# A change to a kernel

A Trainium2 kernel in raw Bass. Each change is traced through the code before it is run; then its result is given, and at the end why.

## The inputs

From the reference program:

~~~python
D_MODEL = 1024
BATCH = 1
SEQ = 256
DEPTH = 2
MEM_TOKENS = 256
GRID_W = 64
A_HEADS = 4
A_HEAD_DIM = D_MODEL // 8
A_WIDTH = A_HEADS * A_HEAD_DIM
A_CONV = 5
A_CHUNK = 128
B_HEADS = 8
B_HEAD_DIM = D_MODEL // 16
B_WIDTH = B_HEADS * B_HEAD_DIM
NA_ROWS = 8
NA_COLS = 16
C_HEADS = 8
C_HEAD_DIM = D_MODEL // 16
C_WIDTH = C_HEADS * 2 * C_HEAD_DIM
Q_BLOCK = 128
X_HEADS = 4
X_HEAD_DIM = D_MODEL // X_HEADS
FFN_HIDDEN = -(-8 * D_MODEL // (3 * 256)) * 256
ROPE_THETA = 10000.0
LN_EPS = 1e-5
DEEPNORM_ALPHA = (2 * DEPTH) ** 0.25
DEEPNORM_BETA = (8 * DEPTH) ** -0.25
N_EVEN = (DEPTH + 1) // 2
N_ODD = DEPTH // 2
EVEN_IN = 4 * A_WIDTH + 4 * A_HEADS + 3 * B_WIDTH
STATE_NEG = -1e30
MEM_LEN = 256
BLOCK_Q = 128
H_A = 8
DH_A = 64
DC_A = 128
H_IDX = 8
DH_IDX = 64
TOPK_MAX = 256
H_SB = 8
DH_SB = 64
C_CONV = 512
CONV_W = 3
W_A = H_A * DH_A
W_SB = H_SB * DH_SB
W_BRANCH = 512
N_BRANCH = 3
H_X = 4
DH_X = 128
D_FF = 2816
N_BUCKETS = 32
MAX_DISTANCE = 128
N_LN = 4
def setup_inputs(seed=0):
    out = dict(first_inputs(seed))
    for name, value in second_inputs(seed + 1).items():
        if name != "x":
            out[name + "_2"] = value
    return out
def setup_inputs(seed=0):
    import zlib
    import numpy as np
    out = dict(_drawn_inputs(seed))
    spreads = {}
    factors = {'even_rpb': 8.0,
     'odd_lambda': 6.864,
     'odd_subln_g': 7.336,
     'b_gate_2': 8.0,
     'kv_norm_g_2': 8.0,
     'rel_bias_2': 8.0}
    for name, (base, spread) in spreads.items():
        noise = np.random.default_rng([zlib.crc32(name.encode()), seed]).standard_normal(out[name].shape)
        drawn = base * np.exp(spread * noise) if base else spread * noise
        out[name] = __import__('jax').numpy.asarray(drawn.astype(out[name].dtype))
    for name, factor in factors.items():
        out[name] = (out[name] * factor).astype(out[name].dtype)
    return out
~~~

## The kernel

This version passes the check below. Parts that the changes do not touch are left out, as marked.

~~~python
from contextlib import ExitStack
import numpy as np
import concourse.bass as bass
from concourse import mybir
F32 = mybir.dt.float32
F32R = mybir.dt.float32r
ALU = mybir.AluOpType
ACT = mybir.ActivationFunctionType
AX = mybir.AxisListType.X
P = 128
D = 1024
KC = D // P
S = 256
TB = S // P
TILE = 2048
# ... lines 16 to 21 stand in the diff
LAM_INIT = 0.8 - 0.6 * float(np.exp(-0.3))
TOPK = 64
FOUND = -3e38
BUCKETS = 32
ROWS = {"even_conv_w": 0, "b_gate_2": 40, "conv_w_2": 88, "kv_norm_g_2": 112, "odd_subln_g": 114}
N_ROWS = 115
CONST = {}
# ... lines 29 to 40 left out
    qc, kc = (i % 64)[:, None], (np.arange(S) % 64)[None, :]
# ... lines 42 to 70 left out
def program(nc, ctx, A, out, LAST=14):
    def sb(name, shape, dt=F32, on=None):
        return (on or ctx).enter_context(nc.sbuf_tensor(name, shape, dt))
    def sem(name):
# ... lines 75 to 84 stand in the diff
    st.close()
    oh = sb("oh", [P, KC, S], F32R)
    ol = sb("ol", [P, KC, S], F32R)
    raw = sb("raw", [P, RAW, TILE])
    wh = sb("wh", [P, PARTS, TILE], F32R)
    wl = sb("wl", [P, PARTS, TILE], F32R)
    gb = sb("gb", [P, 2, D])
    ident = sb("ident", [P, P])
    ones = sb("ones", [P, P])
    st = ExitStack()
# ... lines 95 to 104 left out
    nmax = sb("nmax", [P, 2, 4])
# ... lines 106 to 123 stand in the diff
    qkT = sb("qkT", [P, KC, S], F32, st)
# ... lines 125 to 139 left out
    boneh = sb("boneh", [P, 512], F32, st)
    brel0 = sb("brel0", [BUCKETS, 8], F32, st)
    rpad = sb("rpad", [64, 2, 7, P], F32, st)
    st.close()
    st = ExitStack()
# ... lines 145 to 147 left out
    st = ExitStack()
# ... lines 149 to 152 left out
    dv = sb("dv", [P, TB, D], F32, st)
# ... lines 154 to 159 left out
    st = ExitStack()
# ... lines 161 to 164 left out
    ikT = sb("ikT", [P, S], F32, st)
    ckn = sb("ckn", [P, TB, P], F32, st)
    ckT = sb("ckT", [P, S], F32, st)
    iw = sb("iw", [P, TB, 8], F32, st)
# ... lines 169 to 171 left out
    vs = sb("vs", [P, TB, 512], F32, st)
    top8 = sb("top8", [P, 8], F32, st)
    selm = sb("selm", [P, TB, S], F32, st)
# ... lines 175 to 185 left out
    qsT = z[:, 0, :].rearrange("p (c s) -> p c s", c=4)
# ... lines 187 to 192 stand in the diff
    bank_free = [sem(f"bank_free{b}") for b in range(8)]
# ... lines 194 to 196 left out
    def sig(name):
        if name not in named:
# ... lines 199 to 207 stand in the diff
    turn = {"acc": 0, "work": 0}
    halves = {}
    def result(name):
        b, n, _, _ = where[name]
        return ps[b], b, n
    SUB = []
    for layer in range(2):
        for kind in (("even", "odd")[layer], "cross", "ffn"):
            SUB.append((kind, 1, layer, 0))
    for layer in range(2):
        for kind, which in (("ffn", 0), ("merge", 0), ("cross", 0), ("ffn", 1)):
# ... lines 219 to 225 left out
    def ffn_weights(block_no, layer, which):
        if block_no == 1:
            return A["ffn_w_gu"][layer], A["ffn_w_down"][layer]
        return A["ffn_w_in_2"][layer, which], A["ffn_w_out_2"][layer, which]
    def norm_of(j):
        kind, blk, layer, which = SUB[j]
# ... lines 232 to 239 left out
    def cross_after(j):
        return j + 1 < LAST and SUB[j + 1][0] == "cross"
    def part_of(n, low):
# ... lines 243 to 251 stand in the diff
        b, _, _, freed = where[half_names[n - 1]] if in_banks[n - 1] else (None,) * 4
        if in_banks[n - 1]:
            eng.wait_ge(bank_free[b], freed)
# ... lines 255 to 258 left out
    def _(pe):
        owed = [0]
        counted = [0]
        def mm(o, a, b, start, stop, full=None, transpose=False):
# ... lines 263 to 269 stand in the diff
                counted[0] += owed[0]
                owed[0] = 0
        def take(name, ring="work", frees=1):
            b = turn[ring] % 4 + (4 if ring == "work" else 0)
            turn[ring] += 1
            if given[b]:
                pe.wait_ge(bank_free[b], given[b])
            given[b] += frees
            uses[b] += 1
            assert name not in where, name
            where[name] = [b, uses[b], 0, given[b]]
            return ps[b]
# ... lines 282 to 299 stand in the diff
            mm(o, ah, bh, False, last, full)
        def parts(name, in_bank=True):
            halves[name] = len(halves)
            half_names.append(name)
            copies.append((copies[-1] if copies else 0) + (not in_bank))
            in_banks.append(in_bank)
        def await_parts(n=None):
            await_halves(pe, len(halves) if n is None else n)
        def proj_T(name, pieces, nk, sh, sl, k0=0, ring="work", frees=1):
            h, l = weights(pieces, nk)
            o = take(name, ring, frees)
            for m in range(2):
                for k in range(nk):
                    c = slice(m * P, m * P + P)
                    three(o[:, m * S:m * S + S], h[:, k, c], l[:, k, c], sh[:, k0 + k, :], sl[:, k0 + k, :],
                          k == 0, k == nk - 1, name if m == 1 and k == nk - 1 else None)
            owed[0] += 1
        def proj_N(names, W, c0, width, k_total, sh, sl, steps=None, ring="work"):
# ... lines 318 to 332 left out
        def to_T(name, src, ring="work"):
# ... lines 334 to 337 left out
        def x_to_T(i, blocks=range(TB)):
# ... lines 339 to 353 left out
        def y_tile(j, W, half, k0, kc):
# ... lines 355 to 368 stand in the diff
        def y_step(j, W, half, k0, kc, sh, sl):
# ... lines 370 to 373 left out
        def out_proj(j, W, kc, sh, sl, need=None, steps=None):
# ... lines 375 to 402 stand in the diff
            tok = slice(t * P, t * P + P)
            width = h.shape[-1]
# ... lines 405 to 446 stand in the diff
            proj_T(("bgate", l_, n, i), [A["w_mix_in_2"][l_][:, c0:c0 + S]], KC, xh, xl)
        def conv_tile(l_, i):
            what, c0 = (("cc", 3272), ("ch", 3784), ("cb", 2760))[i % 3]
# ... lines 450 to 456 left out
        def cross_kv(j):
            _, blk, layer, _ = SUB[j]
            _, _, wkv, _, c = cross_of(blk, layer)
            await_parts()
            for n in range(2 * c):
                proj_T(("xk", j, n), [wkv[:, n * S:n * S + S]], KC, mh, ml)
            for half in range(c):
                for k0 in (0, 4):
                    if k0 and half == c - 1:
# ... lines 466 to 471 stand in the diff
            o = take(name)
# ... lines 473 to 476 left out
        def cross(j):
            _, blk, layer, _ = SUB[j]
            _, wq, _, wo, c = cross_of(blk, layer)
            await_parts()
# ... lines 481 to 486 left out
            for t in range(4 + 3):
# ... lines 488 to 499 left out
                if c == 2 and t == 5:
                    await_parts(base + 2)
# ... lines 502 to 513 left out
            out_proj(j, wo, 4 * c, oh, ol, steps=steps[c - 1:], need=lambda k: await_parts(base + k // c))
        def ffn(j):
# ... lines 516 to 534 stand in the diff
            h, l = weights([W[:, 2048:2064]], KC)
            o = take("gates")
            for t in range(TB):
                for k in range(KC):
                    tok = slice(t * P, t * P + P)
# ... lines 540 to 542 left out
            for n in range(4):
                proj_T(("aqk", n), [W[:, n * S:n * S + S]], KC, xh, xl)
                if n == 0:
                    pe.wait_ge(sig("rows_loaded"), 16 * 5)
                    o = take("cols")
# ... lines 548 to 557 stand in the diff
                proj_T(("bq", n), [W[:, 2064 + n * S:2064 + n * S + S]], KC, xh, xl)
# ... lines 559 to 655 left out
        def heads_out(name, u, v_of, p_of, ring="acc"):
# ... lines 657 to 662 left out
        def odd(j):
# ... lines 664 to 690 left out
            for t in range(8 + 3):
# ... lines 692 to 709 left out
                if t >= 3:
                    u = t - 3
                    await_read(("T", unit[0] + u), ("dv", 0, u // 4), ("dv", 1, u // 4))
# ... lines 713 to 720 left out
            await_parts()
# ... lines 722 to 725 left out
            await_parts()
            out_proj(j, wo, KC, oh, ol, steps=[(0, 4), (1, 4)])
# ... lines 728 to 747 stand in the diff
                mm(o[:, t * P:t * P + P], ckn[:, t, :], ident[:, :], True, True, ("ckT", l_) if t == 1 else None,
                   transpose=True)
            await_read(("ik", l_), ("iq", l_, 0), ("iq", l_, 1))
# ... lines 751 to 762 left out
            await_read(*[(what, l_, n) for what in ("qs", "ks") for n in range(2)])
            pe.wait_ge(sig("merge_loaded"), 32 * (l_ + 1))
            for pair in range(4 + 1):
# ... lines 766 to 771 left out
                if pair:
                    await_read(("vs", l_, 0), ("vs", l_, 1))
# ... lines 774 to 826 left out
            for n in range(4):
                for pos, i in enumerate(BRANCHES):
                    if 3 * n + pos >= 8:
                        gate_tile(l_, 3 * n + pos)
                    if n == 0:
                        await_parts(base if i == 0 else stick_parts)
# ... lines 833 to 835 left out
            await_parts(base + 2)
            y_step(j, wo, 0, 0, KC, oh, ol)
            y_step(j, wo, 1, 0, KC, oh, ol)
            await_parts()
# ... lines 840 to 846 left out
        for j, (kind, _, _, _) in enumerate(SUB[:LAST]):
            program_of[kind](j)
    raw_done = []
    for n, (pieces, _, _, _, _) in enumerate(weight_tiles):
        raw_done.append(16 * len(pieces) + (raw_done[n - RAW] if n >= RAW else 0))
    def raw_tile(n):
        _, nk, w, _, _ = weight_tiles[n]
        return raw[:, n % RAW, 0:nk * w]
    @block.scalar
    def _(act):
# ... lines 857 to 860 left out
        def split_to(n):
            while tile[0] <= min(n, len(weight_tiles) - 1):
# ... lines 863 to 874 stand in the diff
            act.wait_ge(bank_full[b], n)
            return ps[b]
        def await_read(name):
            act.wait_ge(bank_free[where[name][0]], where[name][3])
        def free(name, ins):
            ins.then_inc(bank_free[where[name][0]], 1)
# ... lines 881 to 884 left out
        def high(name, dst, src):
            assert halves[name] == high_no[0], name
            high_no[0] += 1
            act.activation(dst, src, ACT.Copy).then_inc(sig("part_high"), 1)
        def wait(name, n):
            act.wait_ge(sig(name), n)
        def quad(ap):
            return ap.rearrange("p (c s) -> p c s", c=4)
        def two(ap):
            return ap.rearrange("p (c s) -> p c s", c=2)
# ... lines 895 to 907 stand in the diff
                    x_to_T(j + 1, [t])
        def out_proj(j):
            if cross_after(j):
                for t in range(TB):
                    for half in range(2):
                        name = ("memT", j + 1, t, half)
                        high(name, mh[:, half * 4:half * 4 + 4, t * P:t * P + P], quad(get(name)[:, :]))
            norm(j)
            if cross_after(j):
                c = cross_of(SUB[j + 1][1], 0)[4]
                for n in range(2 * c):
                    name = ("xk", j + 1, n)
                    o = get(name)
                    free(name, act.activation(xk[:, 2 * n:2 * n + 2, :], two(o[:, :]), ACT.Copy))
                x_to_T(j + 1)
        def exps(g, src, dst, k0=0):
# ... lines 924 to 932 left out
        def softmax(n_units, biased, after, beside=None):
            for t in range(n_units + 3):
# ... lines 935 to 938 left out
# ... lines 939 to 945 stand in the diff
# ... lines 946 to 975 left out
        def ffn(j):
# ... lines 977 to 995 stand in the diff
# ... lines 996 to 998 left out
                free(("aqk", n),
                       act.activation(cpad[:, 2 * n:2 * n + 2, 2:2 + S], two(o[:, :]), ACT.Copy))
# ... lines 1001 to 1009 stand in the diff
# ... lines 1010 to 1019 left out
            act.activation(qkT[:, :, :], qkT[:, :, :], ACT.Silu).then_inc(sig("silu_done"), 1)
# ... lines 1021 to 1038 left out
            for t in range(TB):
                for d in range(2):
                    name = ("ST", d, t)
                    o = get(name)
                    free(name, act.activation(smT[:, d, t, :, :], quad(o[:, :]), ACT.Copy))
# ... lines 1044 to 1050 stand in the diff
                if u % 2:
# ... lines 1052 to 1091 left out
                        free(("S", g, c), exps(g, src, (prob, logit)[t % 2][:, c, :], k0=2 * c))
# ... lines 1093 to 1137 left out
        def merge(j):
            l_ = SUB[j][2]
# ... lines 1140 to 1151 stand in the diff
                    wait("scored", 8 * l_ + u - 1)
# ... lines 1153 to 1219 left out
        for j, (kind, _, _, _) in enumerate(SUB[:LAST]):
            program_of[kind](j)
    @block.vector
    def _(dve):
# ... lines 1224 to 1228 left out
        def split_to(n):
            while tile[0] <= min(n, len(weight_tiles) - 1):
                t = tile[0]
# ... lines 1232 to 1244 stand in the diff
            dve.wait_ge(bank_full[b], n)
            return ps[b]
        def free(name, ins):
            ins.then_inc(bank_free[where[name][0]], 1)
        def await_read(name):
            dve.wait_ge(bank_free[where[name][0]], where[name][3])
        def wait(name, n):
            dve.wait_ge(sig(name), n)
# ... lines 1253 to 1256 left out
        def low(name, dst, src, hi, from_bank=True):
            assert halves[name] == low_no[0], name
            low_no[0] += 1
            wait("part_high", low_no[0])
            assert in_banks[low_no[0] - 1] == from_bank, name
            ins = dve.tensor_tensor(dst, src, hi.bitcast(F32), ALU.subtract)
            if from_bank:
                free(name, ins)
            else:
                ins.then_inc(sig("part_low"), 1)
# ... lines 1267 to 1270 left out
        def two(ap):
            return ap.rearrange("p (c s) -> p c s", c=2)
        def along(v, n):
            return v.unsqueeze(2).broadcast_to([P, v.shape[1], n])
        def x_to_T(i, blocks=range(TB)):
# ... lines 1276 to 1282 stand in the diff
            _, _, c = norm_of(j)
# ... lines 1284 to 1292 stand in the diff
            by_block = not cross_after(j) and SUB[j][0] != "ffn"
# ... lines 1294 to 1351 left out
                free(("S", g), dve.tensor_tensor(logit[:, g % 2, :], o[:, :], bias_of(g), ALU.add))
# ... lines 1353 to 1366 left out
        def cross(j):
            c = cross_of(SUB[j][1], 0)[4]
            base = unit[0]
            def after(u):
                name = ("O", base + u)
# ... lines 1372 to 1399 stand in the diff
# ... lines 1400 to 1663 left out
        def merge(j):
            l_ = SUB[j][2]
# ... lines 1666 to 1672 stand in the diff
                o = get(name)
# ... lines 1674 to 1678 left out
            link(dve.reciprocal(cks[:, 0:2], cks[:, 2:4]))
# ... lines 1680 to 1697 stand in the diff
                    ins = dve.scalar_tensor_tensor(score[:, tb, :], prob[:, u % 2, tb * S:tb * S + S],
# ... lines 1699 to 1701 left out
            def choose(tb):
# ... lines 1703 to 1706 left out
                link(dve.tensor_scalar(selm[:, tb, :], score[:, tb, :], FOUND / 3, NEG, ALU.is_ge, ALU.mult))
# ... lines 1708 to 1714 stand in the diff
# ... lines 1715 to 1787 left out
        for j, (kind, _, _, _) in enumerate(SUB[:LAST]):
            program_of[kind](j)
    @block.gpsimd
    def _(pool):
# ... lines 1792 to 1795 left out
        def await_read(name):
            pool.wait_ge(bank_free[where[name][0]], where[name][3])
# ... lines 1798 to 1820 left out
        def even(j):
# ... lines 1822 to 1838 left out
            for pair in range(4):
# ... lines 1840 to 1844 left out
                pool.dma_start(rpb_d[:, pair * 14 * P:(pair + 1) * 14 * P],
# ... lines 1846 to 1854 stand in the diff
# ... lines 1855 to 1859 left out
            for u in range(2, 8):
# ... lines 1861 to 1863 left out
# ... lines 1864 to 1869 stand in the diff
            b, n, _, _ = where[("dv", 1, 0)]
# ... lines 1871 to 1875 left out
# ... lines 1876 to 1882 stand in the diff
            pool.dma_start(uk[:, :, :], A["w_uk_2"][l_].rearrange("(a b) d c -> (b d) a c", b=2))\
                .then_inc(sig("latent_weights"), 16)
            pool.dma_start(uv[:, :, :], A["w_uv_2"][l_].rearrange("h c d -> c h d")).then_inc(sig("latent_weights"), 16)
            pool.memset(zc[:, :, 0:2], 0.0).then_inc(sig("zc_pads"), 1)
            pool.wait_ge(sig("distances_stored"), 16)
# ... lines 1888 to 1924 left out
        for j, (kind, _, _, _) in enumerate(SUB[:LAST]):
# ... lines 1926 to 1930 left out
        c0 = CONST["ident"][0]
        sp.dma_start(ident[:, :], A["consts"][:, c0:c0 + P]).then_inc(sig("ident_loaded"), 16)
        sp.dma_start(x[:, :, :], A["x"][0].rearrange("(t p) d -> p t d", p=P)).then_inc(sig("x_loaded"), 16)
        for t, (pieces, nk, w, _, _) in enumerate(weight_tiles):
# ... lines 1935 to 1961 left out
~~~

## The check

Each version is built for the chip and then run in the instruction-level simulator with its race detector on. The run must end, and the outputs must be finite and agree with the reference within bounds. A version can fail by a data race, a semaphore race, a deadlock, NaN or inf, wrong values, a read of memory that it has not written, or a refusal by the build. The simulator fills memory that was never written with NaN and refuses most reads of bytes that still belong to an earlier tile.

## Change 1, to the kernel above

~~~diff
--- before.py
+++ after.py
@@ -16,6 +16,7 @@
 RAW, PARTS = 3, 3
 FFN = 2816
 HC = FFN // P
+PAIRS = (HC - 4) // 2
 ALPHA = 4.0 ** 0.25
 EPS = 1e-5
 NEG = -1e30
@@ -75,10 +76,12 @@
         return ctx.enter_context(nc.semaphore(name))
     x = sb("x", [P, TB, D])
     z = sb("z", [P, TB, D])
+    sb("gap_xh", [P, 112])
     xh = sb("xh", [P, KC, S], F32R)
     xl = sb("xl", [P, KC, S], F32R)
+    sb("gap_oh", [P, 16])
     st = ExitStack()
-    btab = sb("btab", [P, 8, 512], F32, st)
+    btab = sb("btab", [8, 512], F32, st)
     st.close()
     st = ExitStack()
     gs = sb("gs", [P, 8, 512], F32, st)
@@ -106,18 +109,28 @@
     psum_e = sb("psum_e", [P, 2, 4])
     rden = sb("rden", [P, 2, 4])
     st = ExitStack()
+    sb("gap_hh", [P, 48], F32, st)
     hh = sb("hh", [P, HC, S], F32R, st)
     hl = sb("hl", [P, HC, S], F32R, st)
     gate_s = sb("gate_s", [P, 2, 512], F32, st)
     hid = sb("hid", [P, 2, 512], F32, st)
     st.close()
     st = ExitStack()
+    sb("gap_mh", [P, 32], F32, st)
     mh = sb("mh", [P, KC, S], F32R, st)
     ml = sb("ml", [P, KC, S], F32R, st)
     mem_n = sb("mem_n", [P, TB, D], F32, st)
     xq = sb("xq", [P, KC, S], F32, st)
     xk = sb("xk", [P, KC, S], F32, st)
     xv = sb("xv", [P, TB, D], F32, st)
+    st.close()
+    st = ExitStack()
+    sb("gap_em", [P, 32], F32, st)
+    em_h = sb("em_h", [P, TILE], F32R, st)
+    em_l = sb("em_l", [P, TILE], F32R, st)
+    en_h = sb("en_h", [P, TILE], F32R, st)
+    sb("gap_en", [P, 3 * 2048 + 1040], F32, st)
+    en_l = sb("en_l", [P, TILE], F32R, st)
     st.close()
     st = ExitStack()
     ec = sb("ec", [P, 768], F32, st)
@@ -187,6 +200,7 @@
     ksT = z[:, 1, :].rearrange("p (c s) -> p c s", c=4)
     smT = z[:, :, :].rearrange("p a (b h l) -> p a b h l", b=2, h=4)
     rpb_d = nc.dram_tensor("rpb_rows", [64, 8 * 7 * P], F32, kind="Internal").ap()
+    row_d = nc.dram_tensor("bias_row", [8, 512], F32, kind="Internal").ap()
     bias_d = nc.dram_tensor("bias_rows", [P, 8 * 512], F32, kind="Internal").ap()
     ps = [ctx.enter_context(nc.psum_tensor(f"bank{b}", [P, 512], F32)) for b in range(8)]
     bank_full = [sem(f"bank_full{b}") for b in range(8)]
@@ -199,9 +213,9 @@
             named[name] = sem(name)
         return named[name]
     weight_tiles = []
-    held_by = {}
-    ring_tiles = [0]
-    entry_first, entry_tiles = {}, {}
+    ring = []
+    free_after = {}
+    entry_last = {}
     where = {}
     uses = [0] * 8
     given = [0] * 8
@@ -243,9 +257,17 @@
         _, nk, w, slot, _ = weight_tiles[n]
         if slot == "front":
             return (front_h, front_l)[low][:, 0:nk * w]
+        if slot == "side":
+            return (oh, ol)[low][:, :, :].rearrange("p k s -> p (k s)")[:, 0:nk * w]
         if slot == "back":
             return (hh, hl)[low][:, 0:KC, :].rearrange("p k s -> p (k s)")[:, 0:nk * w]
+        if slot == "mem":
+            return (em_h, em_l)[low][:, 0:nk * w]
+        if slot == "note":
+            return (en_h, en_l)[low][:, 0:nk * w]
         return (wh, wl)[low][:, slot, 0:nk * w]
+    def ring_tile(r):
+        return ring[min(r, len(ring) - 1)]
     half_names, copies, in_banks, mem_start = [], [], [], {}
     def await_halves(eng, n):
         eng.wait_ge(sig("part_high"), n)
@@ -263,7 +285,7 @@
             ins = pe.transpose(o, a, b) if transpose else pe.matmul(o, a, b, start=start, stop=stop)
             if full is not None:
                 bank = where[full][0]
-                where[full][2] = min(len(weight_tiles) - 1, counted[0])
+                where[full][2] = min(len(ring) - 1, counted[0])
                 ins.then_inc(bank_full[bank], 1)
             elif owed[0]:
                 ins.then_inc(sig("weights_used"), owed[0])
@@ -282,18 +304,25 @@
         def await_read(*names):
             for name in names:
                 pe.wait_ge(bank_free[where[name][0]], where[name][3])
-        def weights(pieces, nk, slot=None):
+        def order(pieces, nk, slot=None):
             n = len(weight_tiles)
             w = sum(piece.shape[-1] for piece in pieces)
             if slot is None:
-                slot = ring_tiles[0] % PARTS
-                ring_tiles[0] += 1
-            weight_tiles.append((pieces, nk, w, slot, held_by.get(slot)))
-            held_by[slot] = n
+                before = len(ring) - PARTS + 1
+                slot = len(ring) % PARTS
+                ring.append(n)
+            else:
+                before = free_after.get(slot, 0)
+            weight_tiles.append((pieces, nk, w, slot, before))
+            return n
+        def arrived(n):
+            _, nk, _, _, _ = weight_tiles[n]
             pe.wait_ge(sig("w_high"), n + 1)
             pe.wait_ge(sig("w_low"), n + 1)
             return (part_of(n, 0).rearrange("p (k c) -> p k c", k=nk),
                     part_of(n, 1).rearrange("p (k c) -> p k c", k=nk))
+        def weights(pieces, nk):
+            return arrived(order(pieces, nk))
         def three(o, ah, al, bh, bl, first, last, full=None):
             mm(o, ah, bl, first, False)
             mm(o, al, bh, False, False)
@@ -355,14 +384,12 @@
             if k0 == 0:
                 for t in range(TB):
                     take(("y", j, t, half), "acc")
-            if SUB[j][0] == "ffn" and half == 1 and k0 == 4:
-                held_by["back"] = len(weight_tiles)
             return weights([W[k0 * P:min(k0 + 4, kc) * P, half * 512:half * 512 + 512]], min(4, kc - k0))
-        def y_products(j, t, half, k0, kc, sh, sl, tile):
+        def y_products(j, t, half, k0, kc, sh, sl, tile, ks=None):
             h, l = tile
             name = ("y", j, t, half)
             o = ps[where[name][0]]
-            for k in range(k0, min(k0 + 4, kc)):
+            for k in ks or range(k0, min(k0 + 4, kc)):
                 tok = slice(t * P, t * P + P)
                 three(o[:, :], sh[:, k, tok], sl[:, k, tok], h[:, k - k0, :], l[:, k - k0, :], k == 0, k == kc - 1,
                       name if k == kc - 1 else None)
@@ -375,28 +402,59 @@
             if steps is None:
                 steps = [(half, k0) for half in range(2) for k0 in range(0, kc, 4)]
             held = 0 if cross_after(j) else min(PARTS, len(steps))
+            enters = j + 1 < LAST and not cross_after(j)
+            early, late = entry_slots(j) if enters else ([], [])
+            tiles = []
             for half, k0 in steps[:len(steps) - held]:
                 if need:
                     need(min(k0 + 4, kc))
                 y_step(j, W, half, k0, kc, sh, sl)
+                if (half, k0) in ((0, 4), (0, 12)) and enters:
+                    tiles.append(order_entry(j + 1, len(tiles), early.pop(0)))
                 if half == 0 and k0 + 4 >= kc and cross_after(j):
                     mem_start[j + 1] = len(halves)
                     mem_to_T(j + 1)
-            tiles = []
+            if enters and kc == HC:
+                free_after["back"] = len(ring) - 1
+                if early:
+                    tiles.append(order_entry(j + 1, len(tiles), early.pop(0)))
+            held_tiles = []
             for half, k0 in steps[len(steps) - held:]:
                 if need:
                     need(min(k0 + 4, kc))
-                tiles.append(y_tile(j, W, half, k0, kc))
-                y_products(j, 0, half, k0, kc, sh, sl, tiles[-1])
+                held_tiles.append(y_tile(j, W, half, k0, kc))
+                while early or late and (half, k0) == steps[-1]:
+                    tiles.append(order_entry(j + 1, len(tiles), (early or late).pop(0)))
+                if (half, k0) == steps[-1]:
+                    if enters:
+                        entry_last[j + 1] = tiles[-1]
+                y_products(j, 0, half, k0, kc, sh, sl, held_tiles[-1])
             for i, (half, k0) in enumerate(steps[len(steps) - held:]):
-                if i == held - 1 and j + 1 < LAST:
+                ks = list(range(k0, min(k0 + 4, kc)))
+                if i == held - 1 and enters:
+                    y_products(j, 1, half, k0, kc, sh, sl, held_tiles[i], ks[:-1])
                     x_to_T(j + 1, [0])
-                y_products(j, 1, half, k0, kc, sh, sl, tiles[i])
+                    ks = ks[-1:]
+                y_products(j, 1, half, k0, kc, sh, sl, held_tiles[i], ks)
                 owed[0] += 1
             if cross_after(j):
                 cross_kv(j + 1)
-            elif j + 1 < LAST:
-                enter(j + 1)
+            elif enters:
+                enter(j + 1, tiles)
+        def entry_slots(j):
+            n = {"ffn": 3, "odd": 2, "merge": 3}[SUB[j + 1][0]]
+            return (["front", "side", "back"][:n], []) if SUB[j][0] == "ffn" else (["mem", "note"], ["front"])
+        def order_entry(i, n, slot):
+            kind, blk, layer, which = SUB[i]
+            if kind == "ffn":
+                w, _ = ffn_weights(blk, layer, which)
+                pieces = ([w[:, 0:S]], [w[:, FFN:FFN + S]], [w[:, S:S + P], w[:, FFN + S:FFN + S + P]])[n]
+                return order(pieces, KC, slot)
+            w = A["odd_w_in"][0] if kind == "odd" else A["w_mix_in_2"][layer]
+            c0 = 2048 if kind == "odd" else 2248
+            if n < 2:
+                return order([w[512 * n:512 * n + 512, c0:c0 + 512]], 4, slot)
+            return order([w[:, 512:640], w[:, 1152:1224]], KC, slot)
         def block_products(name, c0, tile, t, k0, n, first, last, full):
             h, l = tile
             o = ps[where[name][0]]
@@ -405,42 +463,32 @@
             for k in range(n):
                 three(o[:, c0:c0 + width], xh[:, k0 + k, tok], xl[:, k0 + k, tok], h[:, k, :], l[:, k, :],
                       first and k == 0, last and k == n - 1, name if full and k == n - 1 else None)
-        def enter(i):
-            kind, blk, layer, which = SUB[i]
-            entry_first[i] = len(weight_tiles)
-            if kind == "ffn":
-                wgu, _ = ffn_weights(blk, layer, which)
-                need = [(wgu[:, 0:S], KC, "front"), (wgu[:, FFN:FFN + S], KC, "back")]
-            elif kind == "odd":
-                w = A["odd_w_in"][0]
-                need = [(w[0:512, 2048:2560], 4, "front"), (w[512:1024, 2048:2560], 4, "back")]
-            else:
-                w = A["w_mix_in_2"][layer]
-                need = [(w[0:512, 2248:2760], 4, "front"), (w[512:1024, 2248:2760], 4, "back"),
-                        (w[:, 512:640], KC, None)]
-            tiles = []
+        def enter(i, tiles):
+            kind, _, layer, _ = SUB[i]
+            views = []
             for t in range(TB):
                 if t == 1:
                     x_to_T(i, [1])
                 await_parts()
-                if kind == "ffn":
-                    name = ("gu", i, t)
-                    take(name, "acc", frees=2)
-                else:
-                    name = ("dv", t, 0) if kind == "odd" else ("vs", layer, t)
-                    take(name, "acc")
-                for m, (piece, nk, slot) in enumerate(need):
+                for m, n in enumerate(tiles):
                     if t == 0:
-                        tiles.append(weights([piece], nk, slot))
+                        views.append(arrived(n))
+                    tile = views[m]
                     if kind == "ffn":
-                        block_products(name, m * S, tiles[m], t, 0, nk, True, True, m == 1)
+                        name = ("gu", i, t) if m < 2 else ("gv", i, t)
+                        if m != 1:
+                            take(name, "acc", frees=2)
+                        block_products(name, m % 2 * S, tile, t, 0, KC, True, True, m > 0)
                     elif m < 2:
-                        block_products(name, 0, tiles[m], t, 4 * m, nk, m == 0, m == 1, m == 1)
+                        name = ("dv", t, 0) if kind == "odd" else ("vs", layer, t)
+                        if m == 0:
+                            take(name, "acc")
+                        block_products(name, 0, tile, t, 4 * m, 4, m == 0, m == 1, m == 1)
                     else:
                         take(("ckv", layer, t))
-                        block_products(("ckv", layer, t), 0, tiles[m], t, 0, nk, True, True, True)
-            entry_tiles[i] = len(need)
-            owed[0] += len(need)
+                        block_products(("ckv", layer, t), 0, tile, t, 0, KC, True, True, True)
+            for slot in ("front", "side"):
+                free_after[slot] = len(ring) + 1
         def gate_tile(l_, k):
             n, i = k // 3, BRANCHES[k % 3]
             c0 = 4296 + 1024 * i + n * S
@@ -466,6 +514,8 @@
                         x_to_T(j)
                     proj_N([("xv", j, t, half) for t in range(TB)], wkv, 512 * c + half * 512, 512, KC, mh, ml, [k0],
                            "acc" if half == c - 1 else "work")
+            for slot in ("mem", "note"):
+                free_after[slot] = len(ring)
         def transposed_probs(u, src):
             pe.wait_ge(sig("prob_ready"), unit[0] + u + 1)
             name = ("T", unit[0] + u)
@@ -516,19 +566,23 @@
             _, blk, layer, which = SUB[j]
             wgu, wdown = ffn_weights(blk, layer, which)
             base = len(halves)
-            for q in range(1, HC // 2):
-                proj_T(("gate", j, q), [wgu[:, q * S:q * S + S]], KC, xh, xl)
-                if q == 1:
-                    await_read(("gu", j, 0), ("gu", j, 1))
-                    o = take(("hid", j, 0))
-                    for t in range(TB):
-                        for m in range(2):
-                            mm(o[:, m * S + t * P:m * S + t * P + P], hid[:, t, m * P:m * P + P], ident[:, :],
-                               True, True, ("hid", j, 0) if t == 1 and m == 1 else None, transpose=True)
-                    parts(("hid", j, 0))
-                proj_T(("up", j, q), [wgu[:, FFN + q * S:FFN + q * S + S]], KC, xh, xl)
+            c0 = S + P
+            for q in range(PAIRS):
+                proj_T(("gate", j, q), [wgu[:, c0 + q * S:c0 + q * S + S]], KC, xh, xl)
+                if q == 0:
+                    await_read(("gu", j, 0), ("gu", j, 1), ("gv", j, 0), ("gv", j, 1))
+                    for i, ms in enumerate(((0, 1), (2,))):
+                        o = take(("hid_T", j, i))
+                        for m in ms:
+                            for t in range(TB):
+                                mm(o[:, m % 2 * S + t * P:m % 2 * S + t * P + P], hid[:, t, m * P:m * P + P], ident[:, :],
+                                   True, True, ("hid_T", j, i) if t == 1 and m == ms[-1] else None, transpose=True)
+                        parts(("hid_T", j, i))
+                proj_T(("up", j, q), [wgu[:, FFN + c0 + q * S:FFN + c0 + q * S + S]], KC, xh, xl)
                 parts(("hid", j, q), in_bank=False)
-            out_proj(j, wdown, HC, hh, hl, need=lambda k: await_parts(base + (k + 1) // 2))
+            proj_T(("last", j), [wgu[:, FFN - P:FFN], wgu[:, 2 * FFN - P:2 * FFN]], KC, xh, xl, frees=2)
+            parts(("hid", j, PAIRS), in_bank=False)
+            out_proj(j, wdown, HC, hh, hl, need=lambda k: await_parts(base + (1 + k // 2 if k < HC else 3 + PAIRS)))
         def even(j):
             W = A["even_w_in"][0]
             await_parts()
@@ -548,10 +602,8 @@
                     mm(o[:, 0:N_ROWS], prow[0:N_ROWS, :], ident[0:N_ROWS, 0:N_ROWS], True, True, "cols", transpose=True)
             proj_N([("av", t) for t in range(TB)], W, 1024, 512, KC, xh, xl)
             pe.wait_ge(sig("rel_loaded"), 32)
-            for hd in range(8):
-                o = take(("tab", hd), "acc")
-                mm(o[:, :], brel0[:, hd:hd + 1].broadcast_to([BUCKETS, P]), boneh[0:BUCKETS, :], True, True,
-                   ("tab", hd))
+            o = take("tab", "acc")
+            mm(o[0:8, :], brel0[:, :], boneh[0:BUCKETS, :], True, True, "tab")
             for n in range(2):
                 proj_T(("ao", n), [W[:, 1536 + n * S:1536 + n * S + S]], KC, xh, xl)
             def bq_tile(n):
@@ -728,20 +780,14 @@
         def merge(j):
             _, _, l_, _ = SUB[j]
             W = A["w_mix_in_2"][l_]
-            h, l = weights([W[:, 1152:1216], W[:, 1152:1216], W[:, 1216:1224]], KC)
-            o = take(("ik", l_))
-            for k in range(KC):
-                three(o[:, 0:S], h[:, k, 0:P], l[:, k, 0:P], xh[:, k, :], xl[:, k, :], k == 0, k == KC - 1,
-                      ("ik", l_) if k == KC - 1 else None)
-            o = take(("iw", l_))
-            for t in range(TB):
-                for k in range(KC):
-                    tok = slice(t * P, t * P + P)
-                    three(o[:, t * 8:t * 8 + 8], xh[:, k, tok], xl[:, k, tok], h[:, k, P:P + 8], l[:, k, P:P + 8],
-                          k == 0, k == KC - 1, ("iw", l_) if t == 1 and k == KC - 1 else None)
-            owed[0] += 1
             for n in range(2):
                 proj_T(("iq", l_, n), [W[:, 640 + n * S:640 + n * S + S]], KC, xh, xl)
+                if n == 0:
+                    o = take(("ik", l_))
+                    for t in range(TB):
+                        pe.wait_ge(sig("index_keys"), 2 * l_ + t + 1)
+                        mm(o[:, t * P:t * P + P], z[:, 1, t * P:t * P + P], ident[:, :], True, True,
+                           ("ik", l_) if t == 1 else None, transpose=True)
             pe.wait_ge(sig("ckv_normed"), 2 * (l_ + 1))
             o = take(("ckT", l_))
             for t in range(TB):
@@ -863,12 +909,12 @@
                 t = tile[0]
                 act.wait_ge(raw_full[t % RAW], raw_done[t])
                 before = weight_tiles[t][4]
-                if before is not None:
-                    act.wait_ge(sig("weights_used"), before + 1)
+                if before > 0:
+                    act.wait_ge(sig("weights_used"), before)
                 act.activation(part_of(t, 0), raw_tile(t), ACT.Copy).then_inc(sig("w_high"), 1)
                 tile[0] += 1
         def ahead(name, look=PARTS - 1):
-            split_to(where[name][2] + look)
+            split_to(ring_tile(where[name][2] + look))
         def get(name, look=PARTS - 1):
             b, n, _, _ = where[name]
             ahead(name, look)
@@ -895,13 +941,13 @@
         def x_to_T(i, blocks=range(TB)):
             for t in blocks:
                 for half in range(2):
-                    o = get(("xT", i, t, half), 1 if i == 0 or len(blocks) < TB else PARTS - 1)
+                    o = get(("xT", i, t, half), 1 if i == 0 else 0 if len(blocks) < TB else PARTS - 1)
                     high(("xT", i, t, half), xh[:, half * 4:half * 4 + 4, t * P:t * P + P], quad(o[:, :]))
         def norm(j):
             for t in range(TB):
-                ahead(("y", j, 1 if cross_after(j) else t, 1))
-                if j + 1 in entry_first:
-                    split_to(entry_first[j + 1] + (1 if t == 0 else entry_tiles[j + 1] - 1))
+                ahead(("y", j, 1 if cross_after(j) else t, 1), PARTS - 1 if t == 0 or cross_after(j) else 0)
+                if j + 1 in entry_last:
+                    split_to(entry_last[j + 1])
                 wait("var_ready", 2 * j + t + 1)
                 act.activation(mv[:, t, 2:3], mv[:, t, 1:2], ACT.Sqrt).then_inc(sig("std_ready"), 1)
                 if j + 1 < LAST and not cross_after(j):
@@ -939,7 +985,7 @@
                 if t < n_units:
                     g = unit[0] + t
                     if biased:
-                        split_to(where[("S", g)][2] + PARTS - 1)
+                        split_to(ring_tile(where[("S", g)][2] + PARTS - 1))
                         src = logit[:, g % 2, :]
                     else:
                         src = get(("S", g))
@@ -977,19 +1023,30 @@
             for t in range(TB):
                 o = get(("gu", j, t))
                 free(("gu", j, t), act.activation(gate_s[:, t, 0:S], o[:, 0:S], ACT.Silu))
-            for q in range(1, HC // 2 + 1):
-                if q < HC // 2:
+                o = get(("gv", j, t))
+                free(("gv", j, t), act.activation(gate_s[:, t, S:S + P], o[:, 0:P], ACT.Silu))
+            for q in range(PAIRS + 2):
+                if q < PAIRS:
                     o = get(("gate", j, q))
-                    if q == 1:
-                        await_read(("gu", j, 1))
+                    if q == 0:
+                        await_read(("gv", j, 0))
+                        await_read(("gv", j, 1))
                     free(("gate", j, q), act.activation(gate_s[:, q % 2, :], o[:, :], ACT.Silu))
-                if q == 1:
-                    o = get(("hid", j, 0))
-                    high(("hid", j, 0), hh[:, 0:2, :], two(o[:, :]))
-                else:
+                elif q == PAIRS:
+                    o = get(("last", j))
+                    free(("last", j), act.activation(gate_s[:, q % 2, 0:S], o[:, 0:S], ACT.Silu))
+                if q == 0:
+                    for i, w in enumerate((2, 1)):
+                        o = get(("hid_T", j, i))
+                        high(("hid_T", j, i), hh[:, 2 * i:2 * i + w, :], o[:, 0:w * S].rearrange("p (c s) -> p c s", c=w))
+                elif q <= PAIRS:
                     ahead(("up", j, q - 1))
                     await_read(("up", j, q - 1))
-                    high(("hid", j, q - 1), hh[:, 2 * q - 2:2 * q, :], two(hid[:, (q - 1) % 2, :]))
+                    high(("hid", j, q - 1), hh[:, 2 * q + 1:2 * q + 3, :], two(hid[:, (q - 1) % 2, :]))
+                else:
+                    ahead(("last", j))
+                    await_read(("last", j))
+                    high(("hid", j, PAIRS), hh[:, HC - 1, :], hid[:, PAIRS % 2, 0:S])
             out_proj(j)
         def even(j):
             for n in range(4):
@@ -1001,9 +1058,8 @@
             wait("abs_f", 1)
             link(act.activation(lf[:, 1, :, :], lf[:, 0, :, :], ACT.Exp, scale=-1.0))
             act.activation(lf[:, 2, :, :], lf[:, 1, :, :], ACT.Ln, bias=1.0).then_inc(sig("softplus_f"), 1)
-            for hd in range(8):
-                o = get(("tab", hd))
-                free(("tab", hd), act.activation(btab[:, hd, :], o[:, :], ACT.Copy))
+            o = get("tab")
+            free("tab", act.activation(btab[:, :], o[0:8, :], ACT.Copy))
             for n in range(2):
                 o = get(("ao", n))
                 free(("ao", n), act.activation(ao[:, 2 * n:2 * n + 2, :], two(o[:, :]), ACT.Sigmoid))
@@ -1044,7 +1100,7 @@
             key(1)
             for t in range(TB):
                 await_read(("hT", t))
-                wait("distances_stored", 16)
+                wait("row_stored", 16)
                 high(("aT", t), oh[:, 0:4, t * P:t * P + P], quad(probT[:, t, :]))
             base = unit[0]
             def after(u):
@@ -1140,12 +1196,13 @@
             ahead(("ckv", l_, 1))
             wait("ckv_var", l_ + 1)
             act.activation(cks[:, 2:4], cks[:, 0:2], ACT.Sqrt).then_inc(sig("ckv_std"), 1)
-            o = get(("ik", l_))
-            free(("ik", l_), act.activation(ikT[:, :], o[:, 0:S], ACT.Copy))
             for n in range(2):
                 o = get(("iq", l_, n))
                 free(("iq", l_, n),
                        act.activation(iqT[:, 2 * n:2 * n + 2, :], two(o[:, :]), ACT.Copy))
+                if n == 0:
+                    o = get(("ik", l_))
+                    free(("ik", l_), act.activation(ikT[:, :], o[:, 0:S], ACT.Copy))
             for u in range(8):
                 o = get(("dot", l_, u))
                 if u >= 2:
@@ -1232,13 +1289,13 @@
                 dve.wait_ge(raw_full[t % RAW], raw_done[t])
                 dve.wait_ge(sig("w_high"), t + 1)
                 before = weight_tiles[t][4]
-                if before is not None:
-                    dve.wait_ge(sig("weights_used"), before + 1)
+                if before > 0:
+                    dve.wait_ge(sig("weights_used"), before)
                 dve.tensor_tensor(part_of(t, 1), raw_tile(t), part_of(t, 0).bitcast(F32), ALU.subtract)\
                    .then_inc(sig("w_low"), 1)
                 tile[0] += 1
         def ahead(name, look=PARTS - 1):
-            split_to(where[name][2] + look)
+            split_to(ring_tile(where[name][2] + look))
         def get(name, look=PARTS - 1):
             b, n, _, _ = where[name]
             ahead(name, look)
@@ -1276,7 +1333,7 @@
             for t in blocks:
                 for half in range(2):
                     name = ("xT", i, t, half)
-                    o = get(name, 1 if i == 0 or len(blocks) < TB else PARTS - 1)
+                    o = get(name, 1 if i == 0 else 0 if len(blocks) < TB else PARTS - 1)
                     c = slice(half * 4, half * 4 + 4)
                     low(name, xl[:, c, t * P:t * P + P], quad(o[:, :]), xh[:, c, t * P:t * P + P])
         def out_proj(j):
@@ -1284,9 +1341,9 @@
             def residual(t, half):
                 f = slice(half * 512, half * 512 + 512)
                 name = ("y", j, t, half)
-                if half and j + 1 in entry_first:
-                    split_to(entry_first[j + 1] + (1 if t == 0 else entry_tiles[j + 1] - 1))
-                o = get(name, 1 if t and half and not cross_after(j) else PARTS - 1)
+                if half and j + 1 in entry_last:
+                    split_to(entry_last[j + 1])
+                o = get(name, 0 if t and (half or by_block) and not cross_after(j) else PARTS - 1)
                 free(name, dve.scalar_tensor_tensor(z[:, t, f], x[:, t, f], ALPHA / c, o[:, :], ALU.mult, ALU.add))
                 await_read(name)
                 link(dve.bn_stats(stat[:, t, half, :], z[:, t, f]))
@@ -1372,28 +1429,38 @@
                 o = get(name)
                 k = slice(c * u, c * u + c)
                 low(name, ol[:, k, :], o[:, 0:c * S].rearrange("p (c s) -> p c s", c=c), oh[:, k, :])
-            split_to(where[("S", base)][2] + PARTS - 1)
+            split_to(ring_tile(where[("S", base)][2] + PARTS - 1))
             softmax(4, False, after)
             out_proj(j)
         def ffn(j):
             for t in range(TB):
-                name = ("gu", j, t)
-                o = get(name)
-                dve.wait_ge(bank_free[where[name][0]], where[name][3] - 1)
-                free(name, dve.tensor_tensor(hid[:, t, 0:S], gate_s[:, t, 0:S], o[:, S:2 * S], ALU.mult))
-            o = get(("hid", j, 0))
-            low(("hid", j, 0), hl[:, 0:2, :], two(o[:, :]), hh[:, 0:2, :])
-            for q in range(1, HC // 2 + 1):
-                if q < HC // 2:
-                    name = ("up", j, q)
+                for name, c0, w in ((("gu", j, t), 0, S), (("gv", j, t), S, P)):
                     o = get(name)
-                    await_read(("gate", j, q))
+                    dve.wait_ge(bank_free[where[name][0]], where[name][3] - 1)
+                    free(name, dve.tensor_tensor(hid[:, t, c0:c0 + w], gate_s[:, t, c0:c0 + w], o[:, w:2 * w], ALU.mult))
+            for i, w in enumerate((2, 1)):
+                o = get(("hid_T", j, i))
+                k = slice(2 * i, 2 * i + w)
+                low(("hid_T", j, i), hl[:, k, :], o[:, 0:w * S].rearrange("p (c s) -> p c s", c=w), hh[:, k, :])
+            for q in range(PAIRS + 2):
+                if q <= PAIRS:
+                    name = ("up", j, q) if q < PAIRS else ("last", j)
+                    o = get(name)
+                    if q < PAIRS:
+                        await_read(("gate", j, q))
+                    else:
+                        dve.wait_ge(bank_free[where[name][0]], where[name][3] - 1)
                     if q >= 2:
                         copy_used(("hid", j, q - 2))
-                    free(name, dve.tensor_tensor(hid[:, q % 2, :], gate_s[:, q % 2, :], o[:, :], ALU.mult))
-                if q >= 2:
-                    k = slice(2 * q - 2, 2 * q)
+                    if q < PAIRS:
+                        free(name, dve.tensor_tensor(hid[:, q % 2, :], gate_s[:, q % 2, :], o[:, :], ALU.mult))
+                    else:
+                        free(name, dve.tensor_tensor(hid[:, q % 2, 0:S], gate_s[:, q % 2, 0:S], o[:, S:2 * S], ALU.mult))
+                if 1 <= q <= PAIRS:
+                    k = slice(2 * q + 1, 2 * q + 3)
                     low(("hid", j, q - 1), hl[:, k, :], two(hid[:, (q - 1) % 2, :]), hh[:, k, :], False)
+                elif q > PAIRS:
+                    low(("hid", j, PAIRS), hl[:, HC - 1, :], hid[:, PAIRS % 2, 0:S], hh[:, HC - 1, :], False)
             out_proj(j)
         def even(j):
             o = get("gates")
@@ -1666,7 +1733,10 @@
             for t in range(TB):
                 name = ("ckv", l_, t)
                 o = get(name)
-                free(name, dve.tensor_copy(ckn[:, t, :], o[:, 0:P]))
+                dve.tensor_copy(ckn[:, t, :], o[:, 0:P])
+                dve.tensor_copy(z[:, 1, t * P:t * P + P].rearrange("p (a c) -> p a c", a=2),
+                                o[:, P:P + 64].unsqueeze(1).broadcast_to([P, 2, 64])).then_inc(sig("index_keys"), 1)
+                free(name, dve.tensor_scalar(iw[:, t, :], o[:, 192:200], float(8 ** -0.5 * 64 ** -0.5), None, ALU.mult))
                 await_read(name)
             for t in range(TB):
                 name = ("vs", l_, t)
@@ -1680,18 +1750,13 @@
             for t in range(TB):
                 dve.tensor_scalar(ckn[:, t, :], ckn[:, t, :], cks[:, t:t + 1], None, ALU.mult)\
                    .then_inc(sig("ckv_normed"), 1)
-            name = ("iw", l_)
-            o = get(name)
-            free(name, dve.tensor_scalar(iw[:, :, :], o[:, 0:16].rearrange("p (t h) -> p t h", t=TB),
-                                         float(8 ** -0.5 * 64 ** -0.5), None, ALU.mult))
-            await_read(name)
             g = pc[:, ROWS["kv_norm_g_2"] + l_:ROWS["kv_norm_g_2"] + l_ + 1]
             name = ("ckT", l_)
             o = get(name)
             free(name, dve.tensor_scalar(ckT[:, :], o[:, 0:S], g, None, ALU.mult))
             wait("merge_loaded", 32 * (l_ + 1))
             for u in range(8):
-                split_to(where[("dot", l_, u)][2] + PARTS - 1)
+                split_to(ring_tile(where[("dot", l_, u)][2] + PARTS - 1))
                 await_read(("dot", l_, u))
                 for tb in range(TB):
                     before = sc_[:, tb * S:tb * S + S] if u == 0 else score[:, tb, :]
@@ -1708,7 +1773,7 @@
                 dve.tensor_tensor(selm[:, tb, :], selm[:, tb, :], sc_[:, tb * S:tb * S + S], ALU.add)\
                    .then_inc(sig("chosen"), 1)
             choose(0)
-            split_to(where[("qa", l_, 1)][2] + PARTS - 1)
+            split_to(ring_tile(where[("qa", l_, 1)][2] + PARTS - 1))
             choose(1)
             for pair in range(4 + 1):
                 units = (2 * pair, 2 * pair + 1) if pair < 4 else ()
@@ -1846,9 +1911,8 @@
                                rpad[:, :, :, :].rearrange("p h r c -> p (h r c)"))\
                     .then_inc(sig("rpb_stored"), 16)
                 pool.wait_ge(sig("rpb_stored"), 16 * (pair + 1))
-            await_read(("tab", 7))
-            pool.dma_start(bias_d, btab[:, :, :].rearrange("p h c -> p (h c)"))\
-                .then_inc(sig("distances_stored"), 16)
+            await_read("tab")
+            pool.dma_start(row_d, btab[:, :]).then_inc(sig("row_stored"), 16)
             load(0)
             load(1)
             mask(0)
@@ -1864,6 +1928,9 @@
                 if u >= 3:
                     mask(u - 1)
             mask(7)
+            pool.wait_ge(sig("row_stored"), 16)
+            pool.dma_start(bias_d, row_d.rearrange("h c -> (h c)").partition_broadcast(P))\
+                .then_inc(sig("distances_stored"), 16)
             unit[0] += 8
             biased[0] += 8
         def odd(j):
@@ -1876,7 +1943,7 @@
             unit[0] += 8
         def merge(j):
             l_ = SUB[j][2]
-            b, n, _, _ = where[("vs", l_, 1)]
+            b, n, _, _ = where[("ckv", l_, 1)]
             pool.wait_ge(bank_full[b], n)
             const(sc_[:, :], "topk_causal", 1536, "merge_loaded")
             const(tge[:, :], "tri_ge", P, "merge_loaded")
~~~

### Trace

1. Hunks in order. PAIRS = (22-4)//2 = 9. Gap buffers before `xh`, `oh`, `hh`, `mh`; `btab` becomes [8,512]. New overlay `em_h, em_l, en_h, en_l`. New DRAM `row_d`. `ring`, `free_after`, `entry_last` replace `held_by` and the entry counts; `part_of` gains side (oh/ol), mem, note. `weights` splits into `order` and `arrived`. `out_proj` orders entry tiles early and moves `x_to_T` inside the last product. `enter` adds `gv` banks and a 200-column ckv tile. `ffn` has a third entry chunk, nine pairs and `last`. Even has one `tab` matmul. Merge takes keys through z, with `index_keys`. ACT and DVE mirror these with `ring_tile` and look 0. Pool has `row_stored`, a later `distances_stored`, and waits on ckv instead of vs.

2. Overlay addresses in floats from the set's base. hh starts at 48, hl at 5680, gate_s at 11312, hid at 12336, ending 13360. mh is 32..2080, ml to 4128, mem_n to 6176, xq/xk/xv to 12320. em_h = mh, em_l = ml, en_h = mem_n; en_l starts at 6176+7184 = 13360, right after hid. So `gate_s` writes during entry block t=1 miss all four tiles. hh and hl are written only after `hid_T`, and PE reaches that after every entry product.

3. Does a mem or note tile overwrite mh or ml while they are read? `free_after` is `len(ring)` at the end of `cross_kv`; `weights_used` at that count means the last kv tile was consumed. PE matmuls complete in program order, as the Trainium skill states on its TensorE page, so the mh and mem_n readers are finished too.

4. Ring reuse. Tile r waits for r-PARTS+1 = r-2 uses, that is tiles 0..r-3, matching three slots. Entry tiles no longer add to `owed`, and `before` counts ring tiles only. For front and side, `len(ring)+1` needs the first ring tile after entry to be used; plain `len(ring)` could be signalled at the first entry product, which the +1 excludes.

5. The back tile is hh and hl chunks 0..7. FFN steps are 12, held 3, so the loop does six of half 0 and k0 = 0, 4, 8 of half 1. With L ring tiles then, `before` = L-1 covers (1,4), the last reader of chunks 4..7. Held steps read chunks 12..21. Side: oh's last readers are the cross output products, before `enter(ffn)`; the wait covers them.

6. Can entry splitting deadlock? In ffn, front is ordered at (0,4), side at (0,12), back after the loop. DVE and ACT split through `entry_last` when y(0,1) is full; held tiles L..L+2 wait at most for L uses, already signalled. In cross, the `while early or late and ...` line orders mem and note at a held step and front at the last; their waits are older. PE waits for x block 0 before its final y product, but that product belongs to y(1,1), and block 0 does not depend on y(1,1). No cycle. `ks[:-1]` has one element for k0 = 20 and three for four chunks, so `ks or range` does not fall back.

7. Acc banks in entry: gu0, gv0, gu1, gv1 take the banks of y(0,0), y(1,0), y(0,1), y(1,1). gv0 waits for residual(1,0), which needs only y(1,0), full before entry. gv1 waits for y(1,1), full before entry. Both closed. ACT reads 0:P of gv, DVE waits at given-1 and reads P:2P: two frees, no simultaneous access to the bank.

8. FFN indices. Entry covers columns 0..383; pair q starts at 384+256q, pair 8 ends at 2688, `last` covers 2688..2815. hh chunks: 0,1; 2; pair q at 3+2q; 21. Halves: 2+9+1 = 12. Need: k=4 gives 3, k=8 gives 5, k=20 gives 11, k=22 gives 12; each covers its chunks. The entry products for m=1 use `first` in a bank already holding m=0; that group is closed, so clearing its bits loses nothing.

9. gate_s and hid slots. Gate 0 waits for gv0 and gv1, after the DVE reads of both gu. At q=2 ACT has awaited up 0; at q=9 up 7. DVE overwrites hid after getting both `hid_T`, then uses `copy_used` of q-2. `last` uses slot 1: hid 7's copy is awaited at q=9, and its low part came at q=8.

10. Table. lhsT is brel0 [32,8], rhs boneh [32,512], output o[0:8], all start at partition 0. ACT copies to btab, Pool awaits it, stores row_d. btab shares oh's bytes; `aT` waits on `row_stored` 16 before writing oh. row_d is read after a full 16, and a broadcast source may repeat. Merge waits for `distances_stored`. Other uses of that semaphore in omitted lines cannot be checked.

11. Merge. Tile width 128+72 = 200, 8*200 = 1600 ≤ 2048. Columns 128..191 keys, 192..199 weights. DVE writes z[:,1,t*128...] twice over and increments `index_keys`; PE waits for 2*l_+t+1. Is z[:,1] still needed when t=0 is written? DVE has by then finished its low part of xT block 1, so x block 1 existed. ksT writes follow ks products, after the key transposes in PE order. ACT signals `ckv_std` before reading iq0, so PE's `ckv_normed` wait is not circular. Pool now waits for ckv1, the last reader of the back tile.

12. New early write: iw[:,0,:] lands while PE may read the back tile for ckv1. The previous version already wrote ckn[:,0,:] while vs1 read the back tile. iw sits 512 floats after ckn's start; the buffers ahead are left out, so overlap with 48..2096 or 5680..7728 cannot be decided. Space also: en_l ends at 15408 floats, but the other sets are not printed, so no total forms.

13. Weighing: no printed line gives a race, a cycle or a wrong index. The riskiest new access is the entry tile over hh chunks 0..7, closed by `free_after["back"] = len(ring) - 1`; what remains is unseen layout. The forecast is a pass.

Verdict before the run: it passes the check (chance of passing: 77 in 100).

### Result

The version passed the check. It also gave the right result on a Trainium2 chip.

## Why change 1 passed

A near version failed with a data race:

~~~text
RaceCondition: Single-core race (core 0)
READ(hl) without proper synchronization with prior op WRITE(selm) which is DVE instruction #781, but this READ is only synchronized with DVE instructions through #777.
Prior Instruction I-22225 : DVE TensorCopy out=[dt.float32@selm_set:[[512, 128], [1, 128]]] in=[dt.float32@bank6_set+128:[[512, 128], [0, 2], [1, 64]]]  update:S[index_keys]++1
Current Instruction I-8077 :  PE Matmult out=[dt.float32@bank5_set:[[512, 128], [1, 200]]] in=[dt.float32r@hl_set+1200:[[5632, 128], [1, 200]], dt.float32r@xh_set+1664:[[2048, 128], [1, 128]]] start_tensor_calc=False stop_tensor_calc=False tile_size=(128, 128) tile_position=(0, 0) 
~~~

From that version to this one (the hunks that bear on the fault; 6 others are left out):

~~~diff
--- before.py
+++ after.py
@@ -787,5 +787,5 @@
                     for t in range(TB):
                         pe.wait_ge(sig("index_keys"), 2 * l_ + t + 1)
-                        mm(o[:, t * P:t * P + P], selm[:, 0, t * P:t * P + P], ident[:, :], True, True,
+                        mm(o[:, t * P:t * P + P], z[:, 1, t * P:t * P + P], ident[:, :], True, True,
                            ("ik", l_) if t == 1 else None, transpose=True)
             pe.wait_ge(sig("ckv_normed"), 2 * (l_ + 1))
@@ -1735,5 +1735,5 @@
                 o = get(name)
                 dve.tensor_copy(ckn[:, t, :], o[:, 0:P])
-                dve.tensor_copy(selm[:, 0, t * P:t * P + P].rearrange("p (a c) -> p a c", a=2),
+                dve.tensor_copy(z[:, 1, t * P:t * P + P].rearrange("p (a c) -> p a c", a=2),
                                 o[:, P:P + 64].unsqueeze(1).broadcast_to([P, 2, 64])).then_inc(sig("index_keys"), 1)
                 free(name, dve.tensor_scalar(iw[:, t, :], o[:, 192:200], float(8 ** -0.5 * 64 ** -0.5), None, ALU.mult))
~~~

The most fragile point is where the index keys are parked while PE still computes `("ckv", l_, 1)`. When merge follows an ffn, the third entry tile sits in slot "back", the bytes of `hh` and `hl`. The copy for block 0 comes after DVE's low part of x block 1 and waits for `("ckv", l_, 0)` to be full, but no wait holds it until block 1's products finish.

The passing version writes `z[:, 1, t * P:t * P + P]`. `z` is allocated from `ctx` before the overlays, so the tile cannot share its bytes. Its earlier contents are spent once x block 1 has been normed and transposed.

The near version wrote `selm[:, 0, ...]`. Its message names both sides. DVE #781 copies `bank6_set+128` to the start of `selm` and increments `index_keys`. A PE matmul into bank5 reads `hl_set+1200` with `xh_set+1664`. Since 1200 = 6·200 and 1664 = 6·256 + 128, that is chunk 6 of block 1's ckv product, ordered only after DVE #777. The deciding rule comes from the message: a write into bytes that PE still reads needs an order. The two lines changed from `selm` to `z` remove the overlap. The other differing lines are not needed to explain this message.

The trace in hindsight. The forecast was right. Step 11 decided it for the keys: it asked whether `z[:, 1]` was still needed and closed that with block 1's finished transposes. It did not add that `z` lies outside the overlay holding the back tile, which is the property the near version lacked. Step 13 named another access, the entry tile over `hh`, as the riskiest; its guard in step 5 recounts correctly.

One clause of step 6 is false: DVE and ACT do not split through `entry_last` when y(0,1) is full. DVE's `split_to(entry_last[j + 1])` stands before the `get` that waits for that bank, and ACT's stands before its wait for `var_ready`. The split needs only earlier tile uses, so the conclusion that there is no cycle stands. The recounted overlay addresses, the 12 halves, chunk ranges, ring waits and the 1600-float tile all agree with the code.

Step 12 rested on left-out layout. The pass settles, for the simulator, its doubts about `iw` and space; step 10's doubt about other uses of `distances_stored` is settled likewise. The right result on the chip agrees but proves no ordering by itself.

To carry over. When a prefetched weight tile is moved over a shared overlay, check every scratch buffer written before that tile's last matmul, block by block, for an overlap with its bytes. One cure for such an overlap is to place the early scratch in memory outside the overlay, and to check that memory's own last readers.
